# A change to a kernel

A Trainium2 kernel in Tile. Each change is traced through the code before it is run; then its result is given, and at the end why.

## The inputs

From the reference program:

~~~python
D_MODEL = 1024
BATCH = 1
SEQ = 512
DEPTH = 1
N_META = 16
ATT_HEADS = 4
ATT_HEAD_DIM = 64
ATT_V_DIM = 2 * ATT_HEAD_DIM
REC_HEADS = 4
REC_DK = 128
REC_DV = 128
ATT_WIDTH = ATT_HEADS * ATT_V_DIM
REC_WIDTH = REC_HEADS * REC_DV
MIX_WIDTH = ATT_WIDTH + REC_WIDTH
COL_SIZES = (
    ATT_HEADS * 2 * ATT_HEAD_DIM,
    ATT_HEADS * 2 * ATT_HEAD_DIM,
    ATT_WIDTH,
    REC_HEADS * REC_DK,
    REC_HEADS * REC_DK,
    REC_WIDTH,
    REC_WIDTH,
)
IN_COLS = sum(COL_SIZES)
SPLIT_POINTS = tuple(int(v) for v in np.cumsum(COL_SIZES)[:-1])
Q_BLOCK = 128
REC_CHUNK = 64
ROPE_THETA = 10000.0
PEER_HEADS = 8
PEER_QUERY_DIM = 256
N_KEYS = 128
N_EXPERTS = N_KEYS * N_KEYS
PEER_TOPK = 16
PEER_BLOCK = 128
EPS = 1e-6
kernel_name = "hymba_diffattn_hgrn2_peer"
_drawn_inputs = setup_inputs
def setup_inputs(seed: int = 0) -> dict:
    key = jax.random.key(seed)
    ks = jax.random.split(key, 18)
    nrm = jax.random.normal
    f32 = jnp.float32
    return {
        "x": nrm(ks[0], (BATCH, SEQ, D_MODEL), f32),
        "meta_tokens": nrm(ks[1], (N_META, D_MODEL), f32),
        "mix_norm_w": 1.0 + 0.02 * nrm(ks[2], (DEPTH, D_MODEL), f32),
        "w_in": nrm(ks[3], (DEPTH, D_MODEL, IN_COLS), f32) * D_MODEL ** -0.5,
        "rec_lb_logits": 0.5 * nrm(ks[4], (DEPTH + 1, REC_HEADS * REC_DK), f32),
        "rec_norm_w": 1.0 + 0.02 * nrm(ks[5], (DEPTH, REC_HEADS, REC_DV), f32),
        "diff_lambda_q1": 0.1 * nrm(ks[6], (DEPTH, ATT_HEAD_DIM), f32),
        "diff_lambda_k1": 0.1 * nrm(ks[7], (DEPTH, ATT_HEAD_DIM), f32),
        "diff_lambda_q2": 0.1 * nrm(ks[8], (DEPTH, ATT_HEAD_DIM), f32),
        "diff_lambda_k2": 0.1 * nrm(ks[9], (DEPTH, ATT_HEAD_DIM), f32),
        "diff_subln_w": 1.0 + 0.02 * nrm(ks[10], (DEPTH, ATT_V_DIM), f32),
        "w_out": nrm(ks[11], (DEPTH, MIX_WIDTH, D_MODEL), f32) * MIX_WIDTH ** -0.5,
        "ffn_norm_w": 1.0 + 0.02 * nrm(ks[12], (DEPTH, D_MODEL), f32),
        "peer_w_query": nrm(ks[13], (DEPTH, D_MODEL, PEER_HEADS * PEER_QUERY_DIM), f32) * D_MODEL ** -0.5,
        "peer_subkeys": nrm(ks[14], (DEPTH, PEER_HEADS, 2, N_KEYS, PEER_QUERY_DIM // 2), f32) * (PEER_QUERY_DIM // 2) ** -0.5,
        "peer_u": nrm(ks[15], (DEPTH, N_EXPERTS, D_MODEL), f32) * D_MODEL ** -0.5,
        "peer_v": nrm(ks[16], (DEPTH, N_EXPERTS, D_MODEL), f32) * PEER_HEADS ** -0.5,
        "final_norm_w": 1.0 + 0.02 * nrm(ks[17], (D_MODEL,), f32),
    }
def setup_inputs(seed=0):
    import zlib
    import numpy as np
    out = dict(_drawn_inputs(seed))
    spreads = {}
    factors = {'rec_norm_w': 39.647,
     'diff_lambda_q1': 2.709,
     'diff_lambda_k2': 6.442,
     'diff_subln_w': 26.11,
     'final_norm_w': 23.655,
     'ffn_norm_w': 17.73}
    for name, (base, spread) in spreads.items():
        noise = np.random.default_rng([zlib.crc32(name.encode()), seed]).standard_normal(out[name].shape)
        drawn = base * np.exp(spread * noise) if base else spread * noise
        out[name] = __import__('jax').numpy.asarray(drawn.astype(out[name].dtype))
    for name, factor in factors.items():
        out[name] = (out[name] * factor).astype(out[name].dtype)
    return out
~~~

## The kernel

This version passes the check below. Parts that the changes do not touch are left out, as marked.

~~~python
from contextlib import ExitStack
import concourse.bass as bass
import concourse.tile as tile
from concourse import mybir
from concourse.masks import make_identity
from concourse._compat import with_exitstack
F32 = mybir.dt.float32
F32R = mybir.dt.float32r
F16 = mybir.dt.float16
U32 = mybir.dt.uint32
U8 = mybir.dt.uint8
I16 = mybir.dt.int16
AF = mybir.ActivationFunctionType
OP = mybir.AluOpType
AX = mybir.AxisListType
PSUM = bass.MemoryType.PSUM
DRAM = bass.MemoryType.DRAM
P = 128
D = 1024
KC = D // P
NMETA = 16
SEQ = 512
T = NMETA + SEQ
HALF = T // 2
NTB = SEQ // P
NH = 4
NSET = 16
PH = 8
TOPK = 16
NK = 128
EPS = 1e-6
LAM_INIT = 0.2
FMIN = -3.4028234663852886e38
LEVELS = [1, 2, 4, 8, 16, 32, 64]
ND = 3
DTOK = ND * P
SP = 3
GS = 2.0 ** 14
GB = 32
GI = 4
CBLK = [(0, 1, 16), (1, 1, 8), (2, 2, 5), (4, 4, 3), (8, 8, 1)]
NCAND = sum(n * m for _, n, m in CBLK)
RING = 40
HP = 4
RATE = 0.9
DRAIN = 0.3
W2 = 10
LAG = 2
def row_bcast(ap, n, parts=P):
    return bass.AP(tensor=ap.tensor, offset=ap.offset, ap=[[0, parts], [1, n]])
@with_exitstack
def tile_kernel(
# ... lines 53 to 74 left out
    out,
    dbg=None,
):
    nc = tc.nc
    V, S, G, PE = nc.vector, nc.scalar, nc.gpsimd, nc.tensor
    def dump(name, ap):
        if dbg is not None and name in dbg:
            nc.sync.dma_start(dbg[name], ap)
    persist = ctx.enter_context(tc.tile_pool(name="persist", bufs=1))
    dram = ctx.enter_context(tc.tile_pool(name="dram", bufs=1, space=DRAM))
    h_dram = dram.tile([SEQ, D], F32, name="h_dram")
    g_dram = dram.tile([DTOK // GB, NK, NK, GB], F32, name="g_dram")
    ident = persist.tile([P, P], F32, name="ident")
    make_identity(nc, ident)
    nhalf = persist.tile([P, 32], F32, name="nhalf")
    V.memset(nhalf, -0.5)
    def rstd(dst, ssq, n, width):
        G.tensor_scalar(dst, ssq, 1.0 / n, EPS, op0=OP.mult, op1=OP.add)
        G.tensor_tensor(dst, dst, nhalf[: dst.shape[0], :width], op=OP.pow)
    def split(hi, lo, src, eng=None):
        S.activation(hi, src, AF.Copy)
        (eng or V).tensor_tensor(lo, src, hi.bitcast(F32), op=OP.subtract)
    def mm3(ps, ah, al, bh, bl, first, last):
        PE.matmul(ps, ah, bh, start=first, stop=False)
        PE.matmul(ps, ah, bl, start=False, stop=False)
        PE.matmul(ps, al, bh, start=False, stop=last)
    with ExitStack() as fr:
        rstack = fr.enter_context(ExitStack())
        pa = fr.enter_context(tc.tile_pool(name="pa", bufs=8, space=PSUM))
        pp = pm = pl = psc = pa
        mixp = fr.enter_context(tc.tile_pool(name="mixp", bufs=1, side="right"))
        mixed = mixp.tile([P, NTB, D], F32, name="mixed")
        ssq = mixp.tile([P, NTB, 8], F32, name="ssq")
        rgw = mixp.tile([P, NTB, 512], F32, name="rgw")
        sub8 = mixp.tile([P, P], F32, name="sub8")
        with ExitStack() as pr:
            fc = pr.enter_context(tc.tile_pool(name="fc", bufs=1))
            xp = rstack.enter_context(tc.tile_pool(name="xp", bufs=1, side="right", reuse_waits="tile"))
            wp = rstack.enter_context(tc.tile_pool(name="wp", bufs=2, side="right", reuse_waits="tile"))
            hp_ = pr.enter_context(tc.tile_pool(name="hp", bufs=1))
            tp = pr.enter_context(tc.tile_pool(name="tp", bufs=2))
            hstack = pr.enter_context(ExitStack())
            hg = hstack.enter_context(tc.tile_pool(name="hg", bufs=1, reuse_waits="tile"))
            def w_piece(i):
                wh = wp.tile([P, KC, 256], F32R, name="wh")
                wl = wp.tile([P, KC, 256], F32R, name="wl")
                for s in range(2):
                    ks = slice(s * 4, s * 4 + 4)
                    wr = wp.tile([P, 4, 256], F32, name="wr", bufs=3)
                    nc.sync.dma_start(wr, w_in[i, :, ks])
                    split(wh[:, ks], wl[:, ks], wr)
                return wh, wl
            mw = fc.tile([P, KC], F32, name="mw")
            nc.sync.dma_start(mw, mixw)
            xh = xp.tile([P, KC, T], F32R, name="xh")
            xl = xp.tile([P, KC, T], F32R, name="xl")
            XR = []
            def x_part(kc):
                xr = tp.tile([P, T], F32, name="xr", tag="w2", bufs=W2)
                nc.sync.dma_start(xr, xT[:, kc, :])
                S.activation(xh[:, kc, :], xr, AF.Copy, scale=mw[:, kc : kc + 1])
                V.scalar_tensor_tensor(
                    xl[:, kc, :], xr, mw[:, kc : kc + 1], xh[:, kc, :].bitcast(F32), op0=OP.mult, op1=OP.subtract
                )
                XR.append(xr)
            halves = [(0, HALF), (HALF, T)]
            w_first = [wp.tile([P, KC, 256], F32R, name=n) for n in ("wh", "wl")]
            first = [pp.tile([P, HALF], F32, name="ps_t", tag="pa") for _ in range(4)]
            for kc in range(KC):
                if kc % 2 == 0:
                    wr = wp.tile([P, 4, 256], F32, name="wr", bufs=3)
# ... lines 146 to 155 left out
            def proj_t(w, cb, lo, hi):
                wh, wl = w
                ps = pp.tile([P, hi - lo], F32, name="ps_t", tag="pa")
                for kc in range(KC):
                    cs = slice(cb * P, cb * P + P)
                    mm3(ps, wh[:, kc, cs], wl[:, kc, cs], xh[:, kc, lo:hi], xl[:, kc, lo:hi], kc == 0, kc == KC - 1)
                return ps
            def proj_n(w, lo, hi):
                wh, wl = w
                ps = pp.tile([P, 256], F32, name="ps_n", tag="pa")
                for kc in range(KC):
                    mm3(
                        ps[: hi - lo], xh[:, kc, lo:hi], xl[:, kc, lo:hi], wh[:, kc], wl[:, kc], kc == 0, kc == KC - 1
                    )
                return ps
            def natural(piece0, name, pool):
                dst = pool.tile([P, NTB, 512], F32, name=name)
                dm = pool.tile([NMETA, 512], F32, name=name + "m")
                ws = {}
                steps = []
                def step(i, tb):
                    if i not in ws:
                        ws[i] = w_piece(piece0 + i)
                    cs = slice(i * 256, i * 256 + 256)
                    if tb < NTB:
                        ps = proj_n(ws[i], NMETA + tb * P, NMETA + tb * P + P)
                        S.activation(dst[:, tb, cs], ps, AF.Copy, scale=rv[:, tb : tb + 1])
                    else:
                        ps = proj_n(ws[i], 0, NMETA)
                        S.activation(dm[:, cs], ps[:NMETA], AF.Copy, scale=rv[:NMETA, NTB : NTB + 1])
# ... lines 186 to 188 left out
                return dst, dm, steps
            def run_one(steps):
                if steps:
                    f, *a = steps.pop(0)
                    f(*a)
            Q, QF, KR, FF = [], [], [], []
# ... lines 195 to 197 left out
            for n in (1, 2, 4):
                for a in range(0, KC, 2 * n):
                    (V if n > 1 else G).tensor_tensor(XR[a], XR[a], XR[a + n], op=OP.add)
            ssum = XR[0]
            second = [proj_t(w_second, 0, lo, hi) for lo, hi in halves]
            ones = fc.tile([P, 1], F32, name="ones")
            V.memset(ones, 1.0)
            pss = pm.tile([P, NTB + 1], F32, name="pss", tag="pa")
# ... lines 206 to 209 left out
            rv = fc.tile([P, NTB + 1], F32, name="rv")
# ... lines 211 to 214 left out
            rb = xp.tile([P, T], F32, name="rb")
            prb = pm.tile([P, 4, P], F32, name="prb", tag="pa")
# ... lines 217 to 219 left out
            prm = pm.tile([P, NMETA], F32, name="prm", tag="pa")
            PE.transpose(prm, rv[:NMETA, NTB : NTB + 1].to_broadcast([NMETA, P]), ident[:NMETA, :NMETA])
            V.tensor_copy(rb[:, :NMETA], prm)
            lg = fc.tile([P, 2, NH], F32, name="lg")
            nc.sync.dma_start(lg, lbl)
            lmx = fc.tile([P, NH], F32, name="lmx")
# ... lines 226 to 231 left out
            lb = fc.tile([P, NH], F32, name="lb")
            V.tensor_tensor(lb, lg[:, 0], lmx, op=OP.mult)
            oml = fc.tile([P, NH], F32, name="oml")
            V.tensor_scalar(oml, lb, -1.0, 1.0, op0=OP.mult, op1=OP.add)
            for pc in range(2):
                for cb in range(2):
                    h = pc * 2 + cb
                    z = tp.tile([P, T], F32, name="zf", tag="w2", bufs=W2)
                    for half in range(2):
                        cs = slice(half * HALF, half * HALF + HALF)
                        if pc and cb:
                            ps = proj_t(w_second, cb, *halves[half])
                        else:
                            ps = second[half] if pc else first[cb * 2 + half]
                        V.tensor_tensor(z[:, cs], ps, rb[:, cs], op=OP.mult)
                    f = hp_.tile([P, T], F32, name=f"f{h}", tag=f"f{h}")
                    S.activation(f, z, AF.Sigmoid)
                    V.tensor_scalar(f, f, oml[:, h : h + 1], lb[:, h : h + 1], op0=OP.mult, op1=OP.add)
                    k = hg.tile([P, T], F32, name=f"k{h}")
# ... lines 251 to 253 left out
            lq = fc.tile([P, 4, 64], F32, name="lq")
            nc.sync.dma_start(lq.rearrange("p a b -> p (a b)"), row_bcast(lqk, 256))
            lsum = fc.tile([P, 2], F32, name="lsum")
            lpr = fc.tile([P, 2, 64], F32, name="lpr")
# ... lines 258 to 260 left out
            lam = fc.tile([P, 1], F32, name="lam")
            V.tensor_tensor(lam, lsum[:, 0:1], lsum[:, 1:2], op=OP.subtract)
            V.tensor_scalar(lam, lam, LAM_INIT, None, op0=OP.add)
            nc.sync.dma_start(sub8, row_bcast(sublnw, P))
            V.tensor_scalar(sub8, sub8, 1.0 - LAM_INIT, None, op0=OP.mult)
            recb = fc.tile([P, 512], F32, name="recb")
            nc.sync.dma_start(recb, row_bcast(recw, 512))
            msk = fc.tile([P, 8, P], U8, name="msk")
            for l in range(0, 8, 4):
                mf = tp.tile([P, 4, P], F32, name="mf", tag="w2", bufs=W2)
                nc.sync.dma_start(mf, masks[:, l : l + 4, :])
                G.tensor_copy(msk[:, l : l + 4, :], mf)
            cm = fc.tile([P, P], mybir.dt.bfloat16, name="cm")
            nc.gpsimd.dma_start(cm, cmask)
            idb = fc.tile([P, P], mybir.dt.bfloat16, name="idb")
            V.tensor_copy(idb, ident)
            cosr = xp.tile([P, T], F32, name="cosr")
            sinr = xp.tile([P, T], F32, name="sinr")
# ... lines 279 to 282 left out
            for pc in range(2):
                w = w_piece(2 + pc)
                for cb in range(2):
                    h = pc * 2 + cb
                    ps = proj_t(w, cb, NMETA, T)
                    z = tp.tile([P, T], F32, name="zq", tag="w2", bufs=W2)
                    V.tensor_tensor(z[:, :SEQ], ps, rb[:, NMETA:], op=OP.mult)
                    q = hg.tile([P, SEQ], F32, name=f"q{h}")
                    S.activation(q, z[:, :SEQ], AF.Sigmoid)
                    V.tensor_tensor(q, q, z[:, :SEQ], op=OP.mult)
                    qf = hg.tile([P, SEQ], F32, name=f"qf{h}")
                    V.tensor_tensor(qf, q, FF[h][:, NMETA:], op=OP.mult)
                    Q.append(q)
                    QF.append(qf)
            AT = [hg.tile([P, NTB, P], F32, name=f"at{h}") for h in range(NH)]
            TOT = [(FF[h], NMETA) for h in range(NH)]
            def product(h, l, rhs):
                ps = pl.tile([P, NTB, P], F32, name="ps_l", tag="pa")
                for c in range(NTB):
                    cs = slice(NMETA + c * P, NMETA + c * P + P)
                    PE.matmul(ps[:, c, :], KR[h][:, cs], rhs[:, c * P : c * P + P], start=True, stop=True)
                m = msk[:, l : l + 1, :].to_broadcast([P, NTB, P])
                V.copy_predicated(AT[h], m, ps)
            def level(h, li, L):
                qf, k = QF[h], KR[h]
                tot, off = TOT[h]
                product(h, li + 1, qf)
                nb = SEQ // L
                tr = tot[:, off : off + nb].rearrange("p (b two) -> p b two", two=2)
                qv = qf.rearrange("p (b two l) -> p b two l", two=2, l=L)[:, :, 1, :]
                V.tensor_tensor(qv, qv, tr[:, :, 0:1].to_broadcast([P, nb // 2, L]), op=OP.mult)
                if L < NMETA:
                    ta = tot[:, : off + nb].rearrange("p (b two) -> p b two", two=2)
                    kv = k.rearrange("p (b two l) -> p b two l", two=2, l=L)[:, :, 0, :]
                else:
                    ta = tr
                    kv = k[:, NMETA:].rearrange("p (b two l) -> p b two l", two=2, l=L)[:, :, 0, :]
                n2 = ta.shape[1]
                V.tensor_tensor(kv, kv, ta[:, :, 1:2].to_broadcast([P, n2, L]), op=OP.mult)
                nt = hg.tile([P, n2], F32, name=f"tot{L}", tag=f"tot{L}", bufs=NH)
                V.tensor_tensor(nt, ta[:, :, 0], ta[:, :, 1], op=OP.mult)
                TOT[h] = nt, (NMETA // (2 * L) if L < NMETA else 0)
            vr, vrm, vsteps = natural(4, "vr", hg)
            for h in range(NH):
                G.memset(AT[h], 0.0)
                product(h, 0, Q[h])
            run_one(vsteps)
            for li, L in enumerate(LEVELS):
                for h in range(NH):
                    level(h, li, L)
                    if (li * NH + h) % 3 == 2:
                        run_one(vsteps)
            while vsteps:
                run_one(vsteps)
            va, vam, vsteps = natural(12, "va", hp_)
            def keys(h):
                k = KR[h]
                pk = pm.tile([P, 4, P], F32, name="pk", tag="pa")
                PE.transpose(pk[:NMETA, 0, :], k[:, :NMETA], ident)
                for c in range(NTB - 1):
                    PE.transpose(pk[:, c + 1, :], k[:, NMETA + c * P : NMETA + c * P + P], ident)
                kn = tp.tile([P, 4, P], F32, name="kn", tag="w2", bufs=W2)
                V.tensor_copy(kn[:NMETA, 0], pk[:NMETA, 0])
                S.activation(kn[:, 1:], pk[:, 1:], AF.Copy)
                return kn
            def states(h, kn):
                tot = TOT[h][0]
                pu = pm.tile([P, 4, P], F32, name="pu", tag="pa")
# ... lines 351 to 354 left out
                st = tp.tile([P, 4, P], F32, name="st", tag="w2", bufs=W2)
# ... lines 356 to 361 left out
            def outputs(h, st):
                qf = QF[h]
                hs = slice(h * P, h * P + P)
                po = pm.tile([P, NTB, P], F32, name="po", tag="pa")
                for c in range(NTB):
                    PE.matmul(po[:, c, :], AT[h][:, c, :], vr[:, c, hs], start=True, stop=False)
                    PE.matmul(po[:, c, :], qf[:, c * P : c * P + P], st[:, c, :], start=False, stop=True)
                S.activation(mixed[:, :, 512 + h * P : 512 + h * P + P], po, AF.Copy)
                for c in range(NTB):
                    junk2 = tp.tile([P, P], F32, name="junk2", tag="junk2")
                    S.activation(junk2, po[:, c, :], AF.Square, accum_out=ssq[:, c, 4 + h : 5 + h])
            KN, ST = {}, {}
            for n in range(NH + 2):
                if n < NH:
                    KN[n] = keys(n)
                run_one(vsteps)
                if 0 <= n - 1 < NH:
                    ST[n - 1] = states(n - 1, KN.pop(n - 1))
                if n - 2 >= 0:
                    outputs(n - 2, ST.pop(n - 2))
                    run_one(vsteps)
            while vsteps:
                run_one(vsteps)
            hstack.close()
            aqp = pr.enter_context(tc.tile_pool(name="aqp", bufs=1, reuse_waits="tile"))
            AQ, AK = [], []
            for which, lst, lo in ((8, AQ, NMETA), (10, AK, 0)):
                for pc in range(2):
                    w = w_piece(which + pc)
                    for cb in range(2):
                        n = T - lo
                        raw = tp.tile([P, T], F32, name="raw", tag="w2", bufs=W2)
                        segs = [(lo, T)] if n <= 512 else [(0, HALF), (HALF, T)]
                        for a, b in segs:
                            ps = proj_t(w, cb, a, b)
                            S.activation(raw[:, a - lo : b - lo], ps, AF.Copy, scale=0.125 if lo else 1.0)
                        rot = tp.tile([P, T], F32, name="rot", tag="w2", bufs=W2)
                        for g in range(4):
# ... lines 400 to 403 left out
                        if lo:
                            r = aqp.tile([P, 2, SEQ], F32, name=f"aq{hh}")
# ... lines 406 to 411 left out
                        else:
                            r = hp_.tile([P, T], F32, name=f"ak{hh}", tag=f"f{hh}")
# ... lines 414 to 416 left out
            def scores(h, tb):
                nk = NMETA + (tb + 1) * P
                segs = [(0, nk)] if nk <= 512 else [(0, HALF), (HALF, T)]
                ls = tp.tile([P, 2], F32, name="ls", tag="ls", bufs=4)
                pr_ = []
                pss = []
                for p2 in range(2):
                    for a, b in segs:
                        ps = psc.tile([P, b - a], F32, name="ps_s", tag="pa")
                        lastseg = b == nk
                        PE.matmul(ps, AQ[h][:, p2, tb * P : tb * P + P], AK[h][:, a:b], start=True, stop=not lastseg)
                        if lastseg:
                            PE.matmul(ps[:, b - a - P :], idb, cm, start=False, stop=True)
                        pss.append(ps)
                ns = len(segs)
                nm = tp.tile([P, 4], F32, name="nm", tag="nm", bufs=4)
                for i, ps in enumerate(pss):
                    V.tensor_reduce(nm[:, i : i + 1], ps, axis=AX.X, op=OP.max, negate=True)
                if ns > 1:
                    V.tensor_tensor(nm[:, 0::2], nm[:, 0::2], nm[:, 1::2], op=OP.min)
                for p2 in range(2):
                    pe = tp.tile([P, T], F32, name="pe", tag="w2", bufs=W2)
                    l2 = tp.tile([P, 2], F32, name="l2", tag="l2", bufs=4) if ns > 1 else None
                    for i, (a, b) in enumerate(segs):
                        S.activation(
                            pe[:, a:b],
                            pss[p2 * ns + i],
                            AF.Exp,
                            bias=nm[:, p2 * ns : p2 * ns + 1],
                            accum_out=(l2[:, i : i + 1] if ns > 1 else ls[:, p2 : p2 + 1]),
                        )
                    if ns > 1:
                        V.tensor_tensor(ls[:, p2 : p2 + 1], l2[:, 0:1], l2[:, 1:2], op=OP.add)
                    pr_.append(pe)
                V.reciprocal(ls, ls)
                V.tensor_tensor(ls[:, 1:2], ls[:, 1:2], lam, op=OP.mult)
                p0, p1 = pr_
                V.tensor_scalar(p1[:, :nk], p1[:, :nk], ls[:, 1:2], None, op0=OP.mult)
                V.scalar_tensor_tensor(p0[:, :nk], p0[:, :nk], ls[:, 0:1], p1[:, :nk], op0=OP.mult, op1=OP.subtract)
                return h, tb, p0
            def turn(h, tb, p0):
                wt = tp.tile([P, NTB, P], F32, name="wt", tag="w2", bufs=W2)
                ptr = pm.tile([P, NTB, P], F32, name="ptr", tag="pa")
                for c in range(tb + 1):
                    PE.transpose(ptr[:, c, :], p0[:, NMETA + c * P : NMETA + c * P + P], ident)
                S.activation(wt[:, : tb + 1], ptr[:, : tb + 1], AF.Copy)
                wtm = tp.tile([NMETA, P], F32, name="wtm", tag="wtm")
                ptm = pl.tile([NMETA, P], F32, name="ptm", tag="pa")
                PE.transpose(ptm, p0[:, :NMETA], ident)
                S.activation(wtm, ptm, AF.Copy)
                return h, tb, wt, wtm
            def mix(h, tb, wt, wtm):
                hs = slice(h * P, h * P + P)
                po = pm.tile([P, P], F32, name="poa", tag="pa")
                PE.matmul(po, wtm, vam[:, hs], start=True, stop=False)
                for c in range(tb + 1):
                    PE.matmul(po, wt[:, c, :], va[:, c, hs], start=False, stop=(c == tb))
                S.activation(mixed[:, tb, hs], po, AF.Copy)
                junk2 = tp.tile([P, P], F32, name="junk2", tag="junk2")
                S.activation(junk2, po, AF.Square, accum_out=ssq[:, tb, h : h + 1])
            wg = {}
            def rg_step(i, tb):
                if i not in wg:
                    wg[i] = w_piece(6 + i)
                cs = slice(i * 256, i * 256 + 256)
                ps = proj_n(wg[i], NMETA + tb * P, NMETA + tb * P + P)
                S.activation(rgw[:, tb, cs], ps, AF.Copy, scale=rv[:, tb : tb + 1])
            def rg_done(tbs):
                for tb in tbs:
                    sg = tp.tile([P, 512], F32, name="sg", tag="w2", bufs=W2)
                    S.activation(sg, rgw[:, tb], AF.Sigmoid)
                    V.tensor_tensor(sg, sg, recb, op=OP.mult)
                    V.tensor_tensor(rgw[:, tb], sg, rgw[:, tb], op=OP.mult)
            rsteps = [(rg_step, i, tb) for tb in range(NTB) for i in range(2)]
            order = [(h, tb) for tb in range(NTB) for h in range(NH)]
            for _ in range(1):
                run_one(rsteps)
            A, B, F = [], [], []
            M, X, xbn_box = {}, {}, []
            def s1(tb):
                rs = tq.tile([P, 8], F32, name="rs", tag="rs", bufs=NTB)
                rstd(rs, ssq[:, tb], P, 8)
                for h in range(NH):
                    hs = slice(h * P, h * P + P)
                    V.scalar_tensor_tensor(
                        mixed[:, tb, hs], mixed[:, tb, hs], rs[:, h : h + 1], sub8, op0=OP.mult, op1=OP.mult
                    )
                    h2 = slice(512 + h * P, 512 + h * P + P)
                    V.scalar_tensor_tensor(
                        mixed[:, tb, h2], mixed[:, tb, h2], rs[:, 4 + h : 5 + h], rgw[:, tb, hs], op0=OP.mult, op1=OP.mult
                    )
                mh = tq.tile([P, KC, P], F32R, name="mh", tag="mh")
                ml = tq.tile([P, KC, P], F32R, name="ml", tag="ml")
                for g in range(2):
                    pt = pm.tile([P, 4, P], F32, name="pt", tag="pa")
                    for i in range(4):
                        PE.transpose(pt[:, i, :], mixed[:, tb, (g * 4 + i) * P : (g * 4 + i + 1) * P], ident)
                    split(mh[:, g * 4 : g * 4 + 4], ml[:, g * 4 : g * 4 + 4], pt)
                M[tb] = mh, ml
            def s2(tb, s):
                mh, ml = M[tb]
                if s == 0:
                    X[tb] = tq.tile([P, D], F32, name="xn2", tag="xn2")
                    nc.sync.dma_start(X[tb], x[tb * P : tb * P + P, :])
                xn = X[tb]
                cs = slice(s * 512, s * 512 + 512)
                ps = pp.tile([P, 512], F32, name="ps_o", tag="pa")
                for kc in range(KC):
                    mm3(ps, mh[:, kc], ml[:, kc], woh[:, kc, cs], wol[:, kc, cs], kc == 0, kc == KC - 1)
                V.tensor_tensor(xn[:, cs], ps, xn[:, cs], op=OP.add)
                if s == 0:
                    return
                nc.sync.dma_start(h_dram[tb * P : tb * P + P, :], xn)
                hss = tq.tile([P, 2], F32, name="hss", tag="hss")
                xb = xbn_box[0] if tb == SP else tq.tile([P, D], F32, name="xb", tag="xb", bufs=ND)
                S.activation(xb, xn, AF.Square, accum_out=hss[:, 0:1])
                rstd(hss[:, 1:2], hss[:, 0:1], D, 1)
                V.scalar_tensor_tensor(xb, xn, hss[:, 1:2], ffb, op0=OP.mult, op1=OP.mult)
                X[tb] = xb
            def wo_part(kc):
                wr = tq.tile([P, D], F32, name="wor", tag="xb", bufs=ND)
                nc.sync.dma_start(wr, w_out[kc * P : kc * P + P, :])
                split(woh[:, kc], wol[:, kc], wr, G if kc % 2 == 0 else None)
            side = []
            for n, (h, tb) in enumerate(order):
                A.append(scores(h, tb))
                for _ in range([0, 1, 2, 3, 4, 6].count(n)):
                    run_one(rsteps)
                if len(A) > LAG:
                    B.append(turn(*A.pop(0)))
                run_one(F)
                if len(B) > 1:
                    mix(*B.pop(0))
                if n == 5:
                    rg_done(range(3))
                if n == 6:
                    while rsteps:
                        run_one(rsteps)
                    rstack.close()
                    wo = fr.enter_context(tc.tile_pool(name="wo", bufs=1, side="right", reuse_waits="tile"))
                    tq = fr.enter_context(tc.tile_pool(name="tq", bufs=2, side="right", reuse_waits="tile"))
                    ffb = wo.tile([P, D], F32, name="ffb")
                    nc.sync.dma_start(ffb, row_bcast(ffnw, D))
                    woh = wo.tile([P, KC, D], F32R, name="woh")
                    wol = wo.tile([P, KC, D], F32R, name="wol")
                    side += [(wo_part, kc) for kc in range(KC)]
                run_one(side)
                run_one(side)
                if n == 9:
                    F += [(s1, 0), (s2, 0, 0), (s2, 0, 1)]
                if n == 11:
                    F += [(s1, 1), (s2, 1, 0), (s2, 1, 1)]
                if n == 14:
                    F += [(s1, 2), (s2, 2, 0), (s2, 2, 1)]
            while A or B:
                if A:
                    B.append(turn(*A.pop(0)))
                mix(*B.pop(0))
                if len(F) > 2:
                    run_one(F)
            while len(F) > 1:
                run_one(F)
            rg_done([SP])
            s1(SP)
            run_one(F)
        xbp = ctx.enter_context(tc.tile_pool(name="xbp", bufs=1, reuse_waits="tile"))
        xbn_ = xbp.tile([P, D], F32, name="xbn")
        xbn_box.append(xbn_)
        xbh = xbp.tile([P, KC, SEQ], F32R, name="xbh")
        xbl = xbp.tile([P, KC, SEQ], F32R, name="xbl")
        pst = ctx.enter_context(tc.tile_pool(name="pst", bufs=2, reuse_waits="tile"))
        def u_piece(src, eng=None):
            r = pst.tile([P, KC, P], F32, name="ur", bufs=3)
            nc.sync.dma_start(r, src)
            h = pst.tile([P, KC, P], F32R, name="uh", bufs=3)
            l = pst.tile([P, KC, P], F32R, name="ul", bufs=3)
            split(h, l, r, eng)
            return h, l
        def s3(tb, xb, pool, tag):
            for g in range(2):
                pt = pool.tile([P, 4, P], F32, name="pt", tag=tag)
                for i in range(4):
                    PE.transpose(pt[:, i, :], xb[:, (g * 4 + i) * P : (g * 4 + i + 1) * P], ident)
                ts = slice(tb * P, tb * P + P)
                split(xbh[:, g * 4 : g * 4 + 4, ts], xbl[:, g * 4 : g * 4 + 4, ts], pt)
        qw_first = u_piece(wq[0], G)
        s2(SP, 0)
        s3(0, X.pop(0), pm, "pa")
        s3(1, X.pop(1), pm, "pa")
        s2(SP, 1)
        s3(2, X.pop(2), pm, "pa")
    ringp = ctx.enter_context(tc.tile_pool(name="ringp", bufs=RING, reuse_waits="tile"))
    ph = ctx.enter_context(tc.tile_pool(name="ph", bufs=2, space=PSUM, reuse_waits="tile"))
    spp = ctx.enter_context(tc.tile_pool(name="spp", bufs=1))
    pieces = {}
    def h_load(i, eng=None):
        if i < NK and i not in pieces:
            pieces[i] = u_piece(uT[i], eng)
    def h_parts(i, eng=None, n=1):
        h_load(i, eng)
        if eng is not None and i + 1 < RING:
            h_load(i + 1, eng)
        uh, ul = pieces.pop(i)
        ps = pq.tile([P, SEQ], F32, name="ps_q", tag="pq")[:, :DTOK] if eng is not None and i in (2, 3) else ph.tile([P, DTOK], F32, name="ps_h", tag="ph")
        for kc in range(KC):
            mm3(ps, uh[:, kc], ul[:, kc], xbh[:, kc, :DTOK], xbl[:, kc, :DTOK], kc == 0, kc == KC - 1)
            if kc == KC - 1:
                hr = ringp.tile([P, DTOK], F32, name="hr", tag="hr")
                S.activation(hr, ps, AF.Gelu)
                ring.append(hr)
            if (kc + 1) % (KC // n) == 0:
                yield
    exp_idx = spp.tile([P, P], U32, name="exp_idx")
    exp_g = spp.tile([P, P], F32, name="exp_g")
    ring = []
    with ExitStack() as rt:
        rc = rt.enter_context(tc.tile_pool(name="rc", bufs=1))
        qs = rt.enter_context(ExitStack())
        rw = qs.enter_context(tc.tile_pool(name="rq", bufs=2))
        pq = rt.enter_context(tc.tile_pool(name="pq", bufs=2, space=PSUM, reuse_waits="tile"))
        pg = rt.enter_context(tc.tile_pool(name="pg", bufs=4, space=PSUM, reuse_waits="tile"))
        skt = rw.tile([P, NSET, NK], F32, name="skt", bufs=1)
        nc.sync.dma_start(skt, sk)
        io16 = rc.tile([P, 16], F16, name="io16")
        io128 = rc.tile([P, P, 4], F16, name="io128")
        io_f = rc.tile([P, P], F32, name="io_f")
        G.iota(io_f, pattern=[[1, P]], base=0, channel_multiplier=0, allow_small_or_imprecise_dtypes=True)
        V.tensor_copy(io16, io_f[:, :16])
        starts = rc.tile([P, 16], I16, name="starts")
        o = 0
        for a0, na, nb in CBLK:
            for a in range(a0, a0 + na):
                G.memset(starts[:, a : a + 1], float(o))
                o += nb
        V.tensor_copy(io128, io_f.unsqueeze(2).to_broadcast([P, P, 4]))
        SVA = rc.tile([P, NTB, NSET, TOPK], F32, name="sva")
        SV = [SVA[:, tb] for tb in range(NTB)]
        SI = [rc.tile([P, NSET, TOPK], U32, name=f"si{tb}") for tb in range(NTB)]
        TSA = rc.tile([P, NTB, PH, TOPK], F32, name="tsa")
        TS = [TSA[:, tb] for tb in range(NTB)]
        TI = [rc.tile([P, PH, TOPK], U32, name=f"ti{tb}") for tb in range(NTB)]
        def top16(vals, n, vdst, idst):
            t = rw.tile([P, n], F32, name="t16", tag=f"t16_{n}")
            V.max(vdst[:, 0:8], vals)
            V.max_index(idst[:, 0:8], vdst[:, 0:8], vals)
            V.match_replace(out=t, in_to_replace=vdst[:, 0:8], in_values=vals, imm_value=FMIN)
            V.max(vdst[:, 8:16], t)
            V.max_index(idst[:, 8:16], vdst[:, 8:16], t)
        for s in range(NSET):
            wh, wl = u_piece(wq[s], G) if s else qw_first
            ps = pq.tile([P, SEQ], F32, name="ps_q", tag="pq")
            parts = [slice(0, 256), slice(256, SEQ)] if s == 0 else [slice(0, SEQ)]
            for part in parts:
                if part.start:
                    s3(SP, X.pop(SP), pg, "pg")
                for kc in range(KC):
                    mm3(ps[:, part], wh[:, kc], wl[:, kc], xbh[:, kc, part], xbl[:, kc, part], kc == 0, kc == KC - 1)
            qT = rw.tile([P, SEQ], F32, name="qT")
            S.activation(qT, ps, AF.Copy)
            pss = pg.tile([P, NTB, NK], F32, name="pss", tag="pg")
            for tb in range(NTB):
                PE.matmul(pss[:, tb, :], qT[:, tb * P : tb * P + P], skt[:, s, :], start=True, stop=True)
            for tb in range(NTB):
                top16(pss[:, tb, :], NK, SV[tb][:, s, :], SI[tb][:, s, :])
            if s % 2 == 1:
                hh = s // 2
                cand = rw.tile([P, NTB, NCAND], F32, name="cand")
                o = 0
                for a0, na, nb in CBLK:
                    G.tensor_tensor(
                        cand[:, :, o : o + na * nb].rearrange("p t (a b) -> p t a b", b=nb),
                        SVA[:, :, s - 1, a0 : a0 + na].unsqueeze(3).to_broadcast([P, NTB, na, nb]),
                        SVA[:, :, s, :nb].unsqueeze(2).to_broadcast([P, NTB, na, nb]),
                        op=OP.add,
                    )
                    o += na * nb
                for tb in range(NTB):
                    top16(cand[:, tb], NCAND, TS[tb][:, hh, :], TI[tb][:, hh, :])
        qs.close()
        rw = rt.enter_context(tc.tile_pool(name="rg", bufs=2, reuse_waits="tile"))
        steps = (None for i in range(RING) for _ in h_parts(i, G, HP))
        def run_ahead(n):
            for _ in range(n):
                next(steps, None)
        def route(tb):
            idx = []
            def pick(which, sel, op, key, table, dt):
                eq = rw.tile([P, PH * TOPK, TOPK], dt, name="eq", tag="eq", bufs=1)
                full = [P, PH * TOPK, TOPK]
                S.activation(eq, sel.rearrange("p h k -> p (h k)").unsqueeze(2).to_broadcast(full), AF.Copy)
                V.tensor_tensor(eq, eq, key.unsqueeze(1).to_broadcast(full), op=op)
                eqh = eq.rearrange("p (h k) a -> p h k a", h=PH)
                V.tensor_tensor(eqh, eqh, table.unsqueeze(2).to_broadcast([P, PH, TOPK, TOPK]), op=OP.mult)
                for w in (8, 4, 2):
                    V.tensor_tensor(eq[:, :, :w], eq[:, :, :w], eq[:, :, w : 2 * w], op=OP.add)
                ix = rw.tile([P, PH, TOPK], U32 if dt == I16 else F32, name=f"ix{which}")
                V.tensor_tensor(ix.rearrange("p h k -> p (h k)"), eq[:, :, 0], eq[:, :, 1], op=OP.add)
                return ix
            comb = rw.tile([P, PH, TOPK], I16, name="comb", bufs=1)
            step = rw.tile([P, PH, TOPK], I16, name="step", bufs=1)
            V.scalar_tensor_tensor(
                comb, SI[tb][:, 0::2, :], 64.0, starts.unsqueeze(1).to_broadcast([P, PH, TOPK]), op0=OP.mult, op1=OP.add
            )
            V.tensor_copy(step[:, :, 0:1], comb[:, :, 0:1])
            V.tensor_tensor(step[:, :, 1:], comb[:, :, 1:], comb[:, :, :-1], op=OP.subtract)
            both = pick(0, TI[tb], OP.is_ge, starts, step, I16)
            k1 = rw.tile([P, PH, TOPK], U32, name="k1", bufs=1)
            V.tensor_scalar(k1, both, 6, None, op0=OP.logical_shift_right)
            V.tensor_scalar(both, both, 63, None, op0=OP.bitwise_and)
            ixa = rw.tile([P, PH, TOPK], F32, name="ixa")
            V.tensor_copy(ixa, k1)
            rank = rw.tile([P, PH, TOPK], F16, name="rank", bufs=1)
            V.tensor_tensor(rank, TI[tb], both, op=OP.subtract)
            sif = rw.tile([P, PH, TOPK], F16, name="sif", bufs=1)
            V.tensor_copy(sif, SI[tb][:, 1::2, :])
            idx = [ixa, pick(1, rank, OP.is_equal, io16, sif, F16)]
            if tb == SP:
                V.scalar_tensor_tensor(
                    exp_idx, idx[0].rearrange("p h k -> p (h k)"), float(NK), idx[1].rearrange("p h k -> p (h k)"),
                    op0=OP.mult, op1=OP.add,
                )
                dump("exp_idx", exp_idx)
                dump("exp_g", exp_g)
                return None
            ptp = pg.tile([P, 4, P], F32, name="ptp", tag="pg")
            for i, t in enumerate((idx[0], idx[1], gh[:, tb], TS[tb])):
                PE.transpose(ptp[:, i, :], t.rearrange("p h k -> p (h k)"), ident)
            pmj = rw.tile([P, 4, P], F16, name="pmj")
            S.activation(pmj, ptp, AF.Copy)
            return pmj
        def gates4(pmj, t0, stg, c0):
            oh = rw.tile([P, 4, P, 4], F16, name="oh", bufs=3)
            pgt = pg.tile([P, 4, P], F32, name="pgt", tag="pg")
            tq4 = slice(t0, t0 + 4)
            V.tensor_tensor(
                oh[:, :2],
                io128.unsqueeze(1).to_broadcast([P, 2, P, 4]),
                pmj[:, :2, tq4].unsqueeze(2).to_broadcast([P, 2, P, 4]),
                op=OP.is_equal,
            )
            V.tensor_tensor(
                oh[:, 2:],
                oh[:, 0:1].to_broadcast([P, 2, P, 4]),
                pmj[:, 2:, tq4].unsqueeze(2).to_broadcast([P, 2, P, 4]),
                op=OP.mult,
            )
            for q in range(4):
                PE.matmul(pgt[:, q, :], oh[:, 1, :, q], oh[:, 2, :, q], start=True, stop=False)
                PE.matmul(pgt[:, q, :], oh[:, 1, :, q], oh[:, 3, :, q], start=False, stop=True)
            S.activation(stg[:, :, c0 : c0 + 4].rearrange("p i t -> p t i"), pgt, AF.Copy)
        fl = "p t h k -> p (t h) k"
        mx = rc.tile([P, NTB * PH], F32, name="mx")
# ... lines 769 to 774 left out
        V.tensor_tensor(g3, g3, mx.unsqueeze(2).to_broadcast([P, NTB * PH, TOPK]), op=OP.mult)
        V.tensor_copy(exp_g, TS[SP].rearrange("p h k -> p (h k)"))
        gh16 = rw.tile([P, ND, PH, TOPK], F16, name="gh16", bufs=1)
        gh = rw.tile([P, ND, PH, TOPK], F32, name="gh", bufs=1)
        V.tensor_scalar(TSA[:, :ND], TSA[:, :ND], GS, None, op0=OP.mult)
        V.tensor_copy(gh16, TSA[:, :ND])
        V.tensor_copy(gh, gh16)
        V.tensor_tensor(TSA[:, :ND], TSA[:, :ND], gh, op=OP.subtract)
        route(SP)
        run_ahead(4 * HP)
        nxt = route(0)
        run_ahead(3 * HP)
        acc_ = 0.0
        for tb in range(ND):
            pmj = nxt
            for g0 in range(0, P, GB):
                stg = rw.tile([P, NK, GB], F32, name="stg", bufs=2)
# ... lines 792 to 796 left out
                for i0 in range(0, NK, 32):
                    nc.sync.dma_start(g_dram[(tb * P + g0) // GB, :, i0 : i0 + 32, :], stg[:, i0 : i0 + 32, :])
                if g0 == P // 2 - GB and tb + 1 < ND:
                    nxt = route(tb + 1)
                    run_ahead(2 * HP)
        run_ahead(RING * HP)
    with ExitStack() as dn:
        dp = dn.enter_context(tc.tile_pool(name="dp", bufs=2))
        gp = dn.enter_context(tc.tile_pool(name="gp", bufs=4))
        py = dn.enter_context(tc.tile_pool(name="py", bufs=1, space=PSUM))
        Y = [[py.tile([P, 512], F32, name=f"y{t}_{s}") for s in range(2)] for t in range(ND)]
        acc = dp.tile([P, D], F32, name="acc", bufs=1)
        hid = dp.tile([P, P], F32, name="hid", bufs=1)
        def u_unit(k):
            ug = gp.tile([P, D], F32, name="ug", tag="gath")
            G.indirect_dma_start(
                out=ug, out_offset=None, in_=u, in_offset=bass.IndirectOffsetOnAxis(ap=exp_idx[:, k : k + 1], axis=0)
            )
            jk = gp.tile([P, D], F32, name="jk", bufs=1)
# ... lines 816 to 822 left out
        def v_unit(k):
            vg = gp.tile([P, D], F32, name="vg", tag="gath")
            G.indirect_dma_start(
                out=vg, out_offset=None, in_=v, in_offset=bass.IndirectOffsetOnAxis(ap=exp_idx[:, k : k + 1], axis=0)
            )
            if k == 0:
                V.tensor_scalar(acc, vg, hid[:, 0:1], None, op0=OP.mult)
            else:
                V.scalar_tensor_tensor(acc, vg, hid[:, k : k + 1], acc, op0=OP.mult, op1=OP.add)
        units = []
# ... lines 833 to 839 left out
        def load_h(tb, tag):
            hx = (dp if tag == "vr" else gp).tile([P, D], F32, name="hx", tag=tag, bufs=3 if tag == "vr" else None)
            nc.sync.dma_start(hx, h_dram[tb * P : tb * P + P, :])
            return hx
        halves = [slice(0, 512), slice(512, D)]
        def finish1(hx, addends):
            sq = gp.tile([P, D], F32, name="jk", bufs=1)
            fs = dp.tile([P, 4], F32, name="fs", bufs=3)
            for r, (cs, (ap, sc)) in enumerate(zip(halves, addends)):
                V.scalar_tensor_tensor(hx[:, cs], ap, sc, hx[:, cs], op0=OP.mult, op1=OP.add)
                S.activation(sq[:, cs], hx[:, cs], AF.Square, accum_out=fs[:, r : r + 1])
            G.tensor_tensor(fs[:, 2:3], fs[:, 0:1], fs[:, 1:2], op=OP.add)
            rstd(fs[:, 3:4], fs[:, 2:3], D, 1)
            return fs
        def finish2(tb, hx, fs):
            for cs, q in zip(halves, (nc.sync, nc.scalar)):
                V.scalar_tensor_tensor(hx[:, cs], hx[:, cs], fs[:, 3:4], fnb[:, cs], op0=OP.mult, op1=OP.mult)
                q.dma_start(out[tb * P : tb * P + P, cs], hx[:, cs])
        dn.enter_context(tc.manual_schedule(engines={mybir.EngineType.DVE}))
        last = []
        for i in range(NK):
            hr = ring.pop(0)
            if i == NK - 6:
                fnb = gp.tile([P, D], F32, name="fnb", tag="gath")
                nc.sync.dma_start(fnb, row_bcast(finw, D))
                hx = load_h(SP, "gath")
            if i == NK - 4:
                fs = finish1(hx, [(acc[:, cs], 1.0) for cs in halves])
            if i == NK - 2:
                finish2(SP, hx, fs)
            if i % GI == 0:
                gsl = dp.tile([P, DTOK // GB, GI, GB], F32, name="gsl", bufs=2)
                nc.sync.dma_start(gsl, g_dram[:, :, i : i + GI, :].rearrange("g j i t -> j g i t"))
            vr_ = dp.tile([P, D], F32, name="vr", tag="vr", bufs=3)
            nc.sync.dma_start(vr_, v[i * P : i * P + P, :])
            vh = dp.tile([P, D], F32R, name="vh")
            vl = dp.tile([P, D], F32R, name="vl")
# ... lines 877 to 879 left out
            wh = dp.tile([P, DTOK], F32R, name="wh")
            wl = dp.tile([P, DTOK], F32R, name="wl")
# ... lines 882 to 892 left out
            if i + RING < NK:
                for _ in h_parts(i + RING):
                    pass
            wsum += 1.0 if i < NK - RING else DRAIN
            goal = min(len(units), int(round(wsum * len(units) / (NK - RING + DRAIN * (RING - 7)))))
            while done < goal:
                units[done][0](units[done][1])
                done += 1
        H = [load_h(t, "vr") for t in range(ND)]
        R = []
# ... lines 903 to 907 left out
def _layout(i):
# ... lines 909 to 931 left out
    inv = (10000.0 ** (-np.arange(0, 64, 2, dtype=np.float64) / 64)).astype(f)
    ang = np.arange(T, dtype=f)[:, None] * inv[None, :]
    cos, sin = np.cos(ang).astype(f).T, np.sin(ang).astype(f).T
    d["cos_t"] = np.concatenate([cos] * 4, 0)
    d["sin_t"] = np.concatenate([-sin, sin] * 2, 0)
    s, t = np.arange(P)[:, None], np.arange(P)[None, :]
    m = [s == t]
    for L in LEVELS:
# ... lines 940 to 943 left out
def kernel(**inputs):
# ... lines 945 to 950 left out
    for name, a in _layout(inputs).items():
        arrays[f"in_{name}_dram"] = a
        args[name] = nc.dram_tensor(
            f"in_{name}_dram", a.shape, mybir.dt.from_np(a.dtype), kind="ExternalInput"
        ).ap()
    o = nc.dram_tensor("out_0_dram", (SEQ, D), F32, kind="ExternalOutput").ap()
    with _tile.TileContext(nc) as tc:
        tile_kernel(tc, out=o, **args)
    r = _run(nc, [arrays], core_ids=[0])
    return r.results[0]["out_0_dram"].reshape(1, SEQ, D)
~~~

## The check

Each version is built for the chip and then run in the instruction-level simulator with its race detector on. The run must end, and the outputs must be finite and agree with the reference within bounds. A version can fail by a data race, a semaphore race, a deadlock, NaN or inf, wrong values, a read of memory that it has not written, or a refusal by the build. The simulator fills memory that was never written with NaN and refuses most reads of bytes that still belong to an earlier tile. Tile gives a tile its slot at its first write; tiles of one tag take their slots in the order in which the code first writes them, while other ready work may be reordered; a deadlock over slots is found when the kernel is built.

## Change 1, to the kernel above

~~~diff
--- before.py
+++ after.py
@@ -561,7 +561,8 @@
                     wol = wo.tile([P, KC, D], F32R, name="wol")
                     side += [(wo_part, kc) for kc in range(KC)]
                 run_one(side)
-                run_one(side)
+                if n < 8:
+                    run_one(side)
                 if n == 9:
                     F += [(s1, 0), (s2, 0, 0), (s2, 0, 1)]
                 if n == 11:
@@ -617,7 +618,7 @@
         if eng is not None and i + 1 < RING:
             h_load(i + 1, eng)
         uh, ul = pieces.pop(i)
-        ps = pq.tile([P, SEQ], F32, name="ps_q", tag="pq")[:, :DTOK] if eng is not None and i in (2, 3) else ph.tile([P, DTOK], F32, name="ps_h", tag="ph")
+        ps = ph.tile([P, DTOK], F32, name="ps_h", tag="ph")
         for kc in range(KC):
             mm3(ps, uh[:, kc], ul[:, kc], xbh[:, kc, :DTOK], xbl[:, kc, :DTOK], kc == 0, kc == KC - 1)
             if kc == KC - 1:
~~~

### Trace

1. The hunks.
- Hunk 1: the second `run_one(side)` in the attention loop runs only for `n < 8`. It moves `wo_part(kc)`, which writes `woh[:, kc]`, `wol[:, kc]` through `wor` (pool `tq`, tag "xb", `bufs=ND` = 3), relative to `s2`, which reads them.
- Hunk 2: in `h_parts`, `ps` for `i` = 2, 3 comes from `ph` (tag "ph", [128, 384] fp32, 2 bufs) instead of a slice of a "pq" tile.

2. Hunk 1, the old schedule. `side` gets its 8 entries at n == 6, ahead of the `run_one(side)` calls of that trip. Two per trip: n=6 parts 0,1; n=7 parts 2,3; n=8 parts 4,5; n=9 parts 6,7. `F` is first filled at the end of n == 9, so all parts were traced before any `s2`.

3. The new schedule. n=6: 0,1. n=7: 2,3. n=8: 4. n=9: 5. n=10: 6. n=11: 7. n=12 to 15: `side` is empty and `run_one` does nothing. All eight parts are still traced.

4. The consumers. Within a trip the order is `scores`, `turn`, `run_one(F)`, `mix`, then `run_one(side)`. `F` = [(s1,0), (s2,0,0), (s2,0,1)] after n=9.
- n=10: `run_one(F)` runs `s1(0)`. It touches `ssq`, `mixed`, `rgw`, `sub8`, `mh`, `ml`, and no `woh`. Part 6 follows at the end of the trip.
- n=11: `run_one(F)` runs `s2(0, 0)`. Part 7 follows only at the end of this trip.
- n=12: `s2(0, 1)`, after part 7.

5. Does `s2(0, 0)` need part 7? It runs
`for kc in range(KC): mm3(ps, mh[:, kc], ml[:, kc], woh[:, kc, cs], wol[:, kc, cs], ...)`
with `cs = slice(0, 512)` and kc = 0 to 7. At kc = 7 the three matmuls read `woh[:, 7, 0:512]` twice and `wol[:, 7, 0:512]` once. The only writer of these bytes is
`split(woh[:, kc], wol[:, kc], wr, G if kc % 2 == 0 else None)`
in `wo_part(7)`, which stands later in program order. No memset or DMA of `woh` or `wol` stands between their `wo.tile` calls and this read. Parts 0 to 6 are written in time. Part 7 is not.

6. Can the scheduler put the write first? Dependencies follow the traced order of accesses. A read traced before a write of the same bytes is a write-after-read pair, so the ScalarE copy into `woh[:, 7]` and the VectorE subtract into `wol[:, 7]` are held behind these matmuls. The tiles have had their slots since part 0 at n=6, so the matmul has an address to read. The accesses are ordered, which rules out a race, and the read meets bytes that `woh` never wrote on every schedule.

7. What those bytes hold. `wo` and `tq` open on `side="right"` straight after `rstack.close()`, which releases `xp` and `wp` on that side. Per partition `xp` held `xh`, `xl` (16896 B each) and `rb`, `cosr`, `sinr` (2112 B each), 40128 B. `wp` held `wh`, `wl` (2 × 8192 B each) and `wr` (3 × 4096 B), 45056 B. Together that is 85184 B. `wo` needs 4096 + 32768 + 32768 = 69632 B, which is less. If `wo` takes the freed range, the 2048 B read per partition from `woh[:, 7]` still belong to an `xp` or `wp` tile, and the simulator refuses that read. Exact addresses are not printed. On fresh bytes the read would be one of memory that the kernel has not written.

8. Does tag "xb" deadlock at build time? Write order: `wor` 0 to 7, then `xb` of tb 0 (n=12, in `s2(0, 1)`), tb 1 (n=15) and tb 2 (after the loop). `wor` 7 needs a free slot of the tag, and that of `wor` 4 is freed by its split at n=8. Its own split waits on the kc = 7 matmuls of `s2(0, 0)`, which need no "xb" slot. The three `xb` tiles can take the slots of `wor` tiles, and each of these is released by its own split. No cycle forms.

9. Hunk 2, space. `ps_h` is 384 × 4 = 1536 B, one bank. Banks stay at `ph` 2 + `pq` 2 + `pg` 4 = 8.

10. Hunk 2, slots. Tile i needs the slot of tile i−2, released by `S.activation(hr, ps, AF.Gelu)`. That line needs one "hr" slot, and `ringp` has `RING` = 40 for i = 0 to 39. The generator is sequential, so each Gelu is traced before the next `ph.tile`. `kc == 0` gives `start=True` on each group, and the Gelu reads exactly the 384 columns written. The hunk costs overlap only.

11. Weighing. Hunk 2 closes on the Gelu that frees each slot. The build should succeed, since no slot cycle or space growth appears. The fault in step 5 is certain: `s2(0, 0)` at n=11 reads `woh[:, 7]` and `wol[:, 7]` before `wo_part(7)` writes them. With the right side just vacated by `xp` and `wp`, the forecast is a refused read of another tile's bytes.

Verdict before the run: it reads memory that it has not written, or goes out of bounds (chance of passing: 2 in 100).

### Result

The version read memory that it had not written, or went out of bounds.

~~~text
RuntimeError: Attempt to read data for sbuf tensor woh_2533 (id: 254) accessed memory that's potentially conflicting with
  - xh_99 (line 129, id: 13)
~~~

## Trying a fix

Steps 5 and 7 found this fault. `woh_2533` is the `woh` that `s2(0, 0)` reads at n=11 before `wo_part(7)`; `xh_99` is the earlier `xp` tile on those bytes. Part 7 must be traced by the end of n=10, so `if n < 8:` stops the doubling too early.

~~~diff
--- before.py
+++ after.py
@@ -562,5 +562,5 @@
                     side += [(wo_part, kc) for kc in range(KC)]
                 run_one(side)
-                if n < 8:
+                if n < 9:
                     run_one(side)
                 if n == 9:
~~~

Parts now run 0,1 at n=6, 2,3 at n=7, 4,5 at n=8, 6 at n=9 and 7 at n=10. `s2(0, 0)` at n=11 then follows every write of `woh` and `wol`, and the slower tail of `side` stays. Tile sizes and the order of tag "xb" are unchanged. The remaining risk is hunk 2, which the first fault hid; its two "ph" slots are each released by the Gelu, so a second fault is unlikely. Chance of passing: 95 in 100.

The patched version passed the check.

The run confirms the cure (simulator only, not run on a chip): part 7 is traced at n=10, ahead of `s2(0, 0)`. The patch gives up most of hunk 1's delay: parts 5 and 6 return to n=8 and n=9, so of the slower tail only part 7 stays, one trip later than in the kernel before the change. The bound "by the end of n=10" holds for the calls where they stand; a `run_one(side)` placed ahead of `run_one(F)` at n=11 would also trace part 7 in time (not run).

## Why change 1 failed

The rule comes from the code and the message: a read must be traced after the write of its bytes, and most reads of bytes of an earlier tile are refused. Before the change, two `run_one(side)` calls per trip finished all eight parts at n=9, before any `s2`.

A chip would be harmed too (not run): leftover SBUF bytes would stand in for `w_out` rows 896 to 1023, corrupting columns 0 to 511 of `xn` for token block 0 and, through the norms, that block's output rows.

The trace in hindsight. Steps 3 to 5 decided it and hold: running the loop by hand, with the order of calls inside each trip, found the early read. Step 7 left open whether `wo` takes the freed range, since addresses are not printed; the message settles it. The build succeeded, which agrees with steps 8 and 10 on slots. The patched version keeps the changed `ps_h` line, so hunk 2 passed the check there, as steps 9 and 10 expected.

To carry over. When a change moves the steps of a queue of producers relative to their consumers, run the loop by hand, with the order of calls inside each trip, and check that each chunk's write is traced before the first read of that chunk.
